# A change to a kernel

A Trainium2 kernel in Tile. Each change is traced through the code before it is run; then its result is given, and at the end why.

## The inputs

From the reference program:

~~~python
D_MODEL = 1024
BATCH = 1
SEQ = 1024
DEPTH = 1
HEAD_DIM = 64
BLOCK_Q = 128
N_SB_HEADS = 4
DIL_PATTERNS = ((128, 1), (512, 4), (2048, 16))
N_DIL_GROUPS = len(DIL_PATTERNS)
N_DIL_HEADS = 4
N_FOX_HEADS = 4
N_DIFF_HEADS = 4
DIFF_QK_DIM = HEAD_DIM // 2
N_BRANCH = 4
BRANCH_WIDTH = 4 * HEAD_DIM
D_FF = 4 * D_MODEL
RMS_EPS = 1e-6
N_ALIBI = N_DIL_GROUPS * N_DIL_HEADS + N_DIFF_HEADS
SB_W = N_SB_HEADS * HEAD_DIM
DIL_W = N_DIL_GROUPS * N_DIL_HEADS * HEAD_DIM
FOX_W = N_FOX_HEADS * HEAD_DIM
DIFF_QK_W = N_DIFF_HEADS * 2 * DIFF_QK_DIM
DIFF_V_W = N_DIFF_HEADS * HEAD_DIM
GATE_W = N_BRANCH * D_MODEL
SPLIT_SIZES = (SB_W,) * 3 + (DIL_W,) * 3 + (FOX_W,) * 3 + (N_FOX_HEADS,) + (DIFF_QK_W, DIFF_QK_W, DIFF_V_W) + (GATE_W,)
D_IN = sum(SPLIT_SIZES)
SPLIT_OFFSETS = tuple(sum(SPLIT_SIZES[:i + 1]) for i in range(len(SPLIT_SIZES) - 1))
kernel_name = 'hybrid_gated_four_mixer_decoder'
_drawn_inputs = setup_inputs
def setup_inputs(seed: int = 0) -> dict:
    key = jax.random.key(seed)
    ks = jax.random.split(key, 16)
    nrm = lambda k, shape, scale: jax.random.normal(k, shape, jnp.float32) * scale
    return {
        'x': nrm(ks[0], (BATCH, SEQ, D_MODEL), 1.0),
        'mix_norm_g': 1.0 + nrm(ks[1], (DEPTH, D_MODEL), 0.05),
        'w_in': nrm(ks[2], (DEPTH, D_MODEL, D_IN), D_MODEL ** -0.5),
        'b_forget': jax.random.uniform(ks[3], (DEPTH, N_FOX_HEADS), jnp.float32, 1.0, 4.0),
        'lambda_q1': nrm(ks[4], (DEPTH, DIFF_QK_DIM), 0.1),
        'lambda_k1': nrm(ks[5], (DEPTH, DIFF_QK_DIM), 0.1),
        'lambda_q2': nrm(ks[6], (DEPTH, DIFF_QK_DIM), 0.1),
        'lambda_k2': nrm(ks[7], (DEPTH, DIFF_QK_DIM), 0.1),
        'diff_norm_g': 1.0 + nrm(ks[8], (DEPTH, HEAD_DIM), 0.05),
        'w_branch': nrm(ks[9], (DEPTH, N_BRANCH, BRANCH_WIDTH, D_MODEL), BRANCH_WIDTH ** -0.5),
        'w_out': nrm(ks[10], (DEPTH, D_MODEL, D_MODEL), D_MODEL ** -0.5),
        'mlp_norm_g': 1.0 + nrm(ks[11], (DEPTH, D_MODEL), 0.05),
        'w_up': nrm(ks[12], (DEPTH, D_MODEL, D_FF), D_MODEL ** -0.5),
        'w_down': nrm(ks[13], (DEPTH, D_FF, D_MODEL), D_FF ** -0.5),
        'final_norm_g': 1.0 + nrm(ks[14], (D_MODEL,), 0.05),
    }
def setup_inputs(seed=0):
    import zlib
    import numpy as np
    out = dict(_drawn_inputs(seed))
    spreads = {}
    factors = {'lambda_k1': 3.351, 'lambda_q2': 6.506, 'lambda_k2': 6.227, 'diff_norm_g': 2.957}
    for name, (base, spread) in spreads.items():
        noise = np.random.default_rng([zlib.crc32(name.encode()), seed]).standard_normal(out[name].shape)
        drawn = base * np.exp(spread * noise) if base else spread * noise
        out[name] = __import__('jax').numpy.asarray(drawn.astype(out[name].dtype))
    for name, factor in factors.items():
        out[name] = (out[name] * factor).astype(out[name].dtype)
    return out
~~~

## The kernel

This version passes the check below. Parts that the changes do not touch are left out, as marked.

~~~python
import math
from contextlib import ExitStack
import numpy as np
import concourse.bass as bass
import concourse.tile as tile
from concourse import mybir
from concourse.masks import make_identity
from concourse._compat import with_exitstack
F32 = mybir.dt.float32
F32R = mybir.dt.float32r
BF16 = mybir.dt.bfloat16
I32 = mybir.dt.int32
# ... lines 13 to 15 left out
PSUM = bass.MemoryType.PSUM
DRAM = bass.MemoryType.DRAM
P = 128
T = 1024
D = 1024
NT = T // P
# ... lines 22 to 28 left out
DIF_Q, DIF_K, DIF_V = 3844, 4100, 4356
GATE = 4612
SLOPES = [float(np.float32(2.0 ** (-8.0 * j / 16))) for j in range(1, 17)]
DIL_SLOPES = (SLOPES[0:4], SLOPES[8:12], SLOPES[12:16])
# ... lines 33 to 42 stand in the diff
    ctx: ExitStack,
    tc: tile.TileContext,
    x: bass.AP,
    mix_norm_g: bass.AP,
# ... lines 47 to 61 left out
):
# ... lines 63 to 66 left out
    dram = ctx.enter_context(tc.tile_pool(name="dram", bufs=1, space=DRAM))
    const = ctx.enter_context(tc.tile_pool(name="const", bufs=1))
    wp = ctx.enter_context(tc.tile_pool(name="wp", bufs=1))
    small = ctx.enter_context(tc.tile_pool(name="small", bufs=1))
    ident = const.tile([P, P], F32, name="ident")
    make_identity(nc, ident)
    ident_b = const.tile([P, P], BF16, name="ident_b")
# ... lines 74 to 78 left out
    zero_col = const.tile([P, 1], F32, name="zero_col")
# ... lines 80 to 83 left out
    def nm(s):
        uid[0] += 1
        return f"{s}_{uid[0]}"
    def wpiece(src, shape):
        n = int(np.prod(shape))
        raw = wp.tile([P, 520], F32, tag="wr", bufs=NWR, name=nm("wr"))[:, :n]
        hi = wp.tile([P, 520], F32R, tag="wh", bufs=NWH, name=nm("wh"))[:, :n]
        lo = wp.tile([P, 520], F32R, tag="wl", bufs=NWH, name=nm("wl"))[:, :n]
        if len(shape) == 2:
            pat = "p (a b) -> p a b"
            nc.sync.dma_start(raw.rearrange(pat, a=shape[0]), src)
        else:
            pat = None
# ... lines 97 to 102 left out
    def wcols(w, off, n):
        kk = 512 // n if n <= 256 else 2
        kk = max(1, kk)
        res = []
# ... lines 107 to 113 left out
        for i, ((ah, al), (bh, bl)) in enumerate(pairs):
# ... lines 115 to 117 left out
    def evac_hi(o, i, scale=1.0):
        nc.scalar.activation(o, i, AF.Copy, scale=scale)
    def evac_lo(o, i, hi, scale=1.0):
# ... lines 121 to 130 left out
    def rms_rstd(xt, sq, n):
        ss = small.tile([P, 1], F32, tag="ss", bufs=4, name=nm("ss"))
        nc.scalar.activation(sq, xt, AF.Square, accum_out=ss)
        return rstd_of(ss, n)
    ys_d = [[dram.tile([P, T], F32, name=f"ys_{n}_{p}") for p in range(2)] for n in range(4)]
    dil_d = [[dram.tile([P, T], F32, name=f"dil_{g}_{p}") for p in range(2)] for g in range(3)]
# ... lines 137 to 139 left out
    cum_d = dram.tile([4, T], F32, name="cum")
    qk_d, v_d = {}, {}
    H = 512
    NH = NK // 2
    PRODUCTS = (("a11", "b11"), ("s2", "t2"), ("a12", "b21"), ("s1", "t1"), ("s3", "t3"), ("s4", "b22"),
# ... lines 145 to 149 left out
        o = [wp.tile([P, 520], F32R, tag=s, bufs=NWH, name=nm(s))[:, :H] for s in ("wh", "wl")]
# ... lines 151 to 153 left out
    hTp = hT_pool_c.enter_context(tc.tile_pool(name="hT", bufs=1, side="right", reuse_waits="tile"))
# ... lines 155 to 158 left out
    cq = small.tile([P, 4, NT], F32, name="cq")
# ... lines 160 to 164 left out
    with ExitStack() as pctx:
# ... lines 166 to 170 left out
        pr_ = pctx.enter_context(tc.tile_pool(name="pr", bufs=1, reuse_waits="tile"))
        def st_tile(n, dt=F32R):
            return pr_.tile([P, 2, H], dt, tag="st", bufs=5, name=nm(n))
        def v_out(key, b0, per, i, c0=0):
# ... lines 175 to 193 left out
        for key in ("fox", "dif", "dil0", "dil1", "dil2", "sb"):
            v_d[key] = [dram.tile([T, 4 * 64], F32, name=nm("v_d")) for _ in range(2)]
        with tc.tile_pool(name="p0", bufs=1, reuse_waits="tile") as p0:
# ... lines 197 to 243 left out
        pp = pctx.enter_context(tc.tile_pool(name="pp", bufs=1, reuse_waits="tile"))
        turn = [0]
# ... lines 246 to 255 left out
                        q = wp.tile([P, 520], F32, tag="wr", bufs=NWR, name=nm("wr"))[:, :H]
# ... lines 257 to 261 left out
        def seven(q, wide, out):
# ... lines 263 to 290 left out
            s1, s2 = [], []
            for s in lanes:
                s1.append(pp.tile([P, H], F32, tag="s", bufs=4, name=nm("s1")))
                s2.append(pp.tile([P, H], F32, tag="s", bufs=4, name=nm("s2")))
# ... lines 295 to 322 left out
        def out_qk(key, scale, dil):
            qk_d[key] = [dram.tile([2, P, T], F32, name=nm("qk_d")) for _ in range(2)]
            def f(c, th, lane, i):
                st = st_tile("qs")
                n = H // dil
                if dil == 1:
                    hi, lo, i_ = st[:, 0], st[:, 1], i
                else:
                    hi, lo = (st[:, s].rearrange("p (r n) -> p r n", r=dil) for s in range(2))
                    i_ = i.rearrange("p (n r) -> p r n", r=dil)
                sc = 1.0 if c else scale
                evac_hi(hi, i_, sc)
                evac_lo(lo, i_, hi, sc)
                d = qk_d[key][c]
                if dil == 1:
                    nc.scalar.dma_start(d[:, :, th * H:(th + 1) * H].rearrange("s p t -> p s t"), st.bitcast(F32))
                else:
                    for s, o in enumerate((hi, lo)):
                        nc.scalar.dma_start(
                            d[s].rearrange("p (r n) -> p r n", r=dil)[:, :, th * n:(th + 1) * n], o.bitcast(F32))
            return f
        def out_v(keys):
            def f(c, th, lane, i):
                v_out(keys[c], 4 * th + 2 * lane, 2, i)
            return f
        def out_gate(nds):
            def f(c, th, lane, i):
                if c == 0 and th == 0:
                    r = st_tile("gs", F32)[:, 0]
                    nc.scalar.copy(r, i)
                    i = r
                nc.scalar.dma_start(gl_d[nds[c]][:, th * H:(th + 1) * H], i)
            return f
        jobs = []
        for pr in range(2):
# ... lines 358 to 364 left out
        for name, qo, ko, scale in (("fox", FOX_Q, FOX_K, -0.125), ("sb", SB_Q, SB_K, 0.125)):
            for pr in range(2):
                jobs.append(((qo + pr * P, ko + pr * P), 0, out_qk((name, pr), scale, 1)))
        for _ in range(NG_PROJ):
            nds = (ahead.pop(0), ahead.pop(0))
            jobs.append(([gate_off(*nd) for nd in nds], 0, out_gate(nds)))
        nxt = load(jobs[0][0], jobs[0][1])
        for i, (offs, wide, out_) in enumerate(jobs):
            q = nxt
# ... lines 374 to 381 stand in the diff
        mask_sb = const.tile([P, P], BF16, name="mask_sb")
        nc.gpsimd.memset(mask_sb, 0.0)
        nc.gpsimd.affine_select(mask_sb, mask_sb, pattern=[[-1, P]], base=-1, channel_multiplier=1,
                                compare_op=ALU.is_ge, fill=-BIG)
        mask_fox = const.tile([P, P], BF16, name="mask_fox")
        nc.gpsimd.memset(mask_fox, 0.0)
        nc.gpsimd.affine_select(mask_fox, mask_fox, pattern=[[-1, P]], base=0, channel_multiplier=1,
                                compare_op=ALU.is_ge, fill=BIG)
        ones_blk_f = wp.tile([P, P], F32, tag="wr", bufs=NWR, name="ones_blk_f")
# ... lines 391 to 402 left out
        lam_in = wp.tile([P, 520], F32, tag="wr", bufs=NWR, name="lam_in")[:, :128].rearrange("p (a b) -> p a b", a=4)
# ... lines 404 to 412 left out
        neg_lam = const.tile([P, 1], F32, name="neg_lam")
# ... lines 414 to 421 left out
        dist = ap_.tile([P, T], F32, tag="s", bufs=NS, name="dist")
        nc.vector.tensor_copy(dist, di)
        nc.gpsimd.affine_select(dist, dist, pattern=[[-1, T]], base=896, channel_multiplier=1,
                                compare_op=ALU.is_ge, fill=BIG)
        dist_w = ap_.tile([P, 256], F32, name="dist_w")
        nc.gpsimd.affine_select(dist_w, dist[:, 768:1024], pattern=[[1, 256]], base=0, channel_multiplier=-1,
                                compare_op=ALU.is_ge, fill=BIG)
        dist_c = ap_.tile([P, P], F32, name="dist_c")
        par = ap_.tile([P, P], I32, tag="ptile", bufs=NPT, name="par")
# ... lines 431 to 476 stand in the diff
        def stat(n, w=1):
            return small.tile([P, w], F32, tag="st", bufs=24, name=nm(n))
        def qk_mm(ps, q, k, kl, qs, ks, stop=True):
            nc.tensor.matmul(ps, q[:, qs], k[:, ks], start=True, stop=False, skip_group_check=True)
            nc.tensor.matmul(ps, q[:, qs], kl[:, ks], start=False, stop=stop, skip_group_check=True)
        def pv(o_ps, groups):
            banks, cur, n = [], [], 0
            for g in groups:
                if n + len(g[2]) > 4:
                    banks.append(cur)
                    cur, n = [], 0
                cur.append(g)
                n += len(g[2])
            banks.append(cur)
            for bank in banks:
                n = sum(len(g[2]) for g in bank) * P
                ps = ps_t.tile([P, 512], F32, tag="t", name=nm("pt"))
                c = 0
                for g in bank:
                    for blk in g[2]:
                        nc.tensor.transpose(ps[:, c:c + P], blk, ident)
                        c += P
                hi = ap_.tile([P, 512], F32R, tag="ptile", bufs=NPT, name=nm("pth"))
                lo = ap_.tile([P, 512], F32R, tag="ptile", bufs=NPT, name=nm("ptl"))
                nc.scalar.copy(hi[:, :n], ps[:, :n])
                nc.vector.tensor_sub(lo[:, :n], ps[:, :n], hi[:, :n].bitcast(F32))
                c = 0
                for v, c0, blks, st, sp in bank:
                    w = len(blks) * P
                    nc.tensor.matmul(o_ps[:, c0:c0 + w], v, hi[:, c:c + w], start=st, stop=False,
                                     skip_group_check=True)
                    nc.tensor.matmul(o_ps[:, c0:c0 + w], v, lo[:, c:c + w], start=False, stop=sp,
                                     skip_group_check=True)
                    c += w
        def o_evac(o_ps, y, h, th, dil):
            tmp = ap_.tile([64, 512], F32, tag="ptile", bufs=NPT, name=nm("otmp"))
            nc.scalar.copy(tmp, o_ps[64:128])
            yr = y[64 * h:64 * h + 64]
            if dil == 1:
                nc.vector.tensor_add(yr[:, th * 512:(th + 1) * 512], o_ps[0:64], tmp)
            else:
                c = dil // 2
                yo = yr.rearrange("p (n r) -> p r n", r=dil)[:, th * c:(th + 1) * c, :]
                nc.vector.tensor_add(yo, o_ps[0:64].rearrange("p (r n) -> p r n", r=c),
                                     tmp.rearrange("p (r n) -> p r n", r=c))
        def chunks(w):
            if w <= 512:
# ... lines 524 to 534 stand in the diff
                else:
                    gr.append((v, c0, bl, kb == 0, False))
            pv(o_ps, gr)
        def y_tile():
            return ap_.tile([P, T], F32, tag="y", bufs=1, name=nm("y"))
        def gate_ahead(n, dm):
            ws = wcols(w_in, gate_off(n, dm), P)
            for th in range(2):
                sl = slice(th * 512, th * 512 + 512)
                ps = ps_lin.tile([P, 512], F32, tag="lin", name=nm("lg"))
                mm3(ps, [(ws[k], (hTh[:, k, sl], hTl[:, k, sl])) for k in range(NK)])
                g = wp.tile([P, 520], F32, tag="wr", bufs=NWR, name=nm("gs"))[:, :512]
# ... lines 547 to 581 stand in the diff
            fx = ap_.tile([P, 512], F32, tag="ptile", bufs=NPT, name="fx")
            t1, t2, t3, t4 = (fx[:, j * n:(j + 1) * n] for j in range(4))
            nc.scalar.activation(t1, f, AF.Abs)
            nc.scalar.activation(t1, t1, AF.Exp, scale=-1.0)
# ... lines 586 to 597 left out
            nc.vector.tensor_tensor_scan(cm, one_col[:n].to_broadcast([n, P]), ls, 0.0, op0=ALU.mult, op1=ALU.add)
            nc.tensor.matmul(ps[:n, P:P + 1], cmask, cm[:, P - 1:P], start=True, stop=True, skip_group_check=True)
            off = small.tile([n, 1], F32, name="off")
            nc.vector.tensor_copy(off, ps[:n, P:P + 1])
            nc.vector.tensor_scalar_add(cm, cm, off)
# ... lines 603 to 679 stand in the diff
                sl = slice(th * 512, th * 512 + 512)
                sq = s_tile("sq")[:, 0:512]
                sh = ap_.tile([P, 512], F32R, tag="ptile", bufs=NPT, name=nm("sh"))
                slo = ap_.tile([P, 512], F32R, tag="ptile", bufs=NPT, name=nm("slo"))
# ... lines 684 to 691 left out
                nc.scalar.activation(m, ps, AF.Identity, bias=eps_col)
                nc.scalar.activation(r0, m, AF.Ln)
                nc.scalar.activation(r0, r0, AF.Exp, scale=-0.5)
                nc.vector.tensor_mul(m, m, r0)
                nc.vector.tensor_mul(m, m, r0)
                nc.vector.tensor_scalar(m, m, -0.5, 1.5, op0=ALU.mult, op1=ALU.add)
# ... lines 698 to 744 stand in the diff
            sb = small.tile([64, P], F32, tag="stt", bufs=2, name=nm("stt"))
            nc.scalar.copy(sb, ps[:64, :P])
            nc.scalar.dma_start(st_d[g].rearrange("a h (b p) -> (a h b) p", p=P), sb)
        def dil_weights():
            raw, tok = s_tile("dwr")[0:32], s_tile("dwt")[0:32]
            mns, ls = [], []
            for kind, lst in ((0, mns), (1, ls)):
                for g, dil in enumerate(DILATION):
                    c = slice((3 * kind + g) * P, (3 * kind + g + 1) * P)
                    if g == 0:
                        nc.sync.dma_start(raw[:, c], st_d[g][kind].rearrange("h (b p) -> (h b) p", p=P))
                        lst.append(raw[:, c])
                        continue
                    for h in range(4):
                        nc.sync.dma_start(raw[8 * h:8 * h + 8, c].rearrange("b (r n) -> b r n", r=dil),
                                          st_d[g][kind][h].rearrange("(r b n) -> b r n", r=dil, b=NT))
                    nc.vector.tensor_copy(tok[:, c].rearrange("p (n r) -> p r n", r=dil),
                                          raw[:, c].rearrange("p (r n) -> p r n", r=dil))
                    lst.append(tok[:, c])
            mall = tok[:, 0:P]
            nc.vector.tensor_tensor(mall, mns[0], mns[1], op=ALU.min)
            nc.vector.tensor_tensor(mall, mall, mns[2], op=ALU.min)
            for g in range(3):
                nc.vector.tensor_sub(mns[g], mns[g], mall)
                nc.scalar.activation(mns[g], mns[g], AF.Exp, scale=-1.0)
                nc.vector.tensor_mul(ls[g], ls[g], mns[g])
            nc.vector.tensor_add(ls[0], ls[0], ls[1])
            nc.vector.tensor_add(ls[0], ls[0], ls[2])
            nc.vector.reciprocal(ls[1], ls[0])
            for g in range(3):
# ... lines 775 to 811 stand in the diff
            cur = nxt
            nxt = units[i + 1]() if i + 1 < len(units) else None
            cur()
            for _ in range(N_GATE[i]):
                gate_ahead(*ahead.pop(0))
        assert not ahead
    psA = ctx.enter_context(tc.tile_pool(name="psA", bufs=4, space=PSUM, reuse_waits="tile"))
    psB = ctx.enter_context(tc.tile_pool(name="psB", bufs=4, space=PSUM, reuse_waits="tile"))
    m_ctx = ctx.enter_context(ExitStack())
    hT_pool_c.close()
    mp = m_ctx.enter_context(tc.tile_pool(name="mp", bufs=1, reuse_waits="tile"))
    mh, ml = ([mp.tile([P, NK, 512], F32R, name=f"m{s}_{th}") for th in range(2)] for s in "hl")
    with tc.tile_pool(name="gate", bufs=1, reuse_waits="tile") as gp:
# ... lines 825 to 856 left out
        def gate(n, dm):
            res = []
            for th in range(2):
                sl = slice(th * 512, th * 512 + 512)
                sg = gp.tile([P, 512], F32, tag="sg", bufs=8, name=nm("sg"))
# ... lines 862 to 868 left out
        nxt = gate(*seq[0])
        for i, (n, dm) in enumerate(seq):
            if i % NK == 0:
                ys = split_y(n)
            if i % 2 == 0:
                dp = dm - dm % 2
                bh, bl = wpiece(w_branch[n, :, dp * P:(dp + 2) * P].rearrange("(k p) c -> p k c", p=P), (2, 256))
            sgs = nxt
            if i + 1 < len(seq):
                nxt = gate(*seq[i + 1])
            for th in range(2):
                sl = slice(th * 512, th * 512 + 512)
                sg = sgs[th]
# ... lines 882 to 889 left out
                add = (nc.vector, nc.gpsimd)[th].tensor_add
# ... lines 891 to 901 left out
    h2a = h2a_c.enter_context(tc.tile_pool(name="h2a", bufs=1, reuse_waits="tile", side="right"))
    rw_c = ctx.enter_context(ExitStack())
    rwp = rw_c.enter_context(tc.tile_pool(name="rwp", bufs=1, reuse_waits="tile", side="right"))
    x1_c = ctx.enter_context(ExitStack())
    x1p = x1_c.enter_context(tc.tile_pool(name="x1p", bufs=1, reuse_waits="tile", side="right"))
    tb = {i: [h2a.tile([P, NH, H], F32R, name=f"{i}{s}") for s in "hl"] for i in ("b11", "b21")}
# ... lines 908 to 917 left out
        ss = small.tile([P, 1], F32, tag="ss", bufs=4, name=nm("ss"))
# ... lines 919 to 946 left out
        res = {}
        for n, k0, c0 in (("a11", 0, 0), ("a12", NH, 0), ("a22", NH, P), ("a21", 0, P)):
            src = w_up[k0 * P:(k0 + NH) * P, j * 256 + c0:j * 256 + c0 + P].rearrange("(k p) c -> p k c", p=P)
            if j == 0:
                q = wp.tile([P, 520], F32, tag="wr", bufs=NWR, name=nm("wr"))[:, :H]
# ... lines 952 to 956 left out
    q0 = load_pair(0)
# ... lines 958 to 960 left out
    upt = up_c.enter_context(tc.tile_pool(name="upt", bufs=1, reuse_waits="tile"))
    tb["b22"] = [upt.tile([P, NH, H], F32R, name=f"b22{s}") for s in "hl"]
    for i, m in (("t2", mh[0]), ("t1", ml[0]), ("t3", mh[1]), ("t4", ml[1])):
        tb[i] = [m[:, 0:NH], m[:, NH:NK]]
# ... lines 965 to 988 left out
    up_ = up_c.enter_context(tc.tile_pool(name="up", bufs=1, reuse_waits="tile"))
# ... lines 990 to 1048 left out
    pre = ctx.enter_context(tc.tile_pool(name="pre", bufs=1, reuse_waits="tile", side="right"))
    dn = ctx.enter_context(tc.tile_pool(name="dn", bufs=1, reuse_waits="tile"))
# ... lines 1051 to 1056 left out
            o = wp.tile([P, 520], F32, tag="wr", bufs=NWR, name=nm("br"))[:, :H]
# ... lines 1058 to 1082 left out
        a_, b_ = PRODUCTS[n]
# ... lines 1084 to 1089 left out
    def down(n, key, last, apart=0):
# ... lines 1091 to 1115 left out
        ss = small.tile([P, 1], F32, tag="ss", bufs=4, name=nm("ss"))
# ... lines 1117 to 1134 left out
    for t, ps in down(0, "x", False):
# ... lines 1136 to 1138 left out
    for t, ps in down(5, "z", True):
        add(t, 1, ps)
    for t, ps in down(2, "x", True):
# ... lines 1142 to 1145 left out
    for t, ps in down(4, "w", False):
        add(t + NH, 1, ps)
        early(t, 0)
    for t, ps in down(1, "y", False):
        nc.vector.tensor_add(us[t], ps, us[t])
        nc.gpsimd.tensor_add(x2[t + NH][:, lo_], x2[t + NH][:, lo_], us[t])
    for t, ps in down(3, "y", True):
# ... lines 1153 to 1156 left out
    for t, ps in down(6, "w", True, APART):
# ... lines 1158 to 1162 left out
def kernel(**inputs):
# ... lines 1164 to 1170 left out
    for name in _INS:
        a = _np.ascontiguousarray(inputs[name])
        arrays[f"in_{name}_dram"] = a
        args.append(nc.dram_tensor(f"in_{name}_dram", a.shape, _mybir.dt.from_np(a.dtype), kind="ExternalInput").ap())
# ... lines 1175 to 1182 left out
~~~

## The check

Each version is built for the chip and then run in the instruction-level simulator with its race detector on. The run must end, and the outputs must be finite and agree with the reference within bounds. A version can fail by a data race, a semaphore race, a deadlock, NaN or inf, wrong values, a read of memory that it has not written, or a refusal by the build. The simulator fills memory that was never written with NaN and refuses most reads of bytes that still belong to an earlier tile. Tile gives a tile its slot at its first write; tiles of one tag take their slots in the order in which the code first writes them, while other ready work may be reordered; a deadlock over slots is found when the kernel is built.

## Change 1, to the kernel above

~~~diff
--- before.py
+++ after.py
@@ -33,10 +33,10 @@
 DIF_SLOPES = SLOPES[4:8]
 DILATION = (1, 4, 8)
 NG_PROJ = 5
-N_GATE = (2, 3, 2, 3, 1, 0, 1, 0, 1, 1, 1, 1, 3, 3)
+N_GATE = (2, 2, 2, 2, 1, 0, 1, 0, 1, 0, 1, 0, 1, 0, 1, 0, 1, 1, 1, 1, 2, 1, 1, 0)
 EVAC_LEAD = 1000
 ORDER_N = (3, 2, 1, 0)
-NWR, NWH, NS, NPT, NQK = 4, 4, 5, 6, 8
+NWR, NWH, NS, NPT, NK_, NQ_ = 4, 4, 10, 8, 4, 3
 LAM_INIT = 0.8 - 0.6 * math.exp(0.0)
 @with_exitstack
 def kernel_body(
@@ -374,8 +374,8 @@
             nxt = load(jobs[i + 1][0], jobs[i + 1][1]) if i + 1 < len(jobs) else None
             seven(q, wide, out_)
     with ExitStack() as actx:
-        ps_lin = actx.enter_context(tc.tile_pool(name="ps_lin", bufs=3, space=PSUM))
-        ps_sc = actx.enter_context(tc.tile_pool(name="ps_sc", bufs=2, space=PSUM))
+        ps_lin = actx.enter_context(tc.tile_pool(name="ps_lin", bufs=2, space=PSUM))
+        ps_sc = actx.enter_context(tc.tile_pool(name="ps_sc", bufs=3, space=PSUM))
         ps_t = actx.enter_context(tc.tile_pool(name="ps_t", bufs=2, space=PSUM))
         ps_o = actx.enter_context(tc.tile_pool(name="ps_o", bufs=1, space=PSUM))
         ap_ = actx.enter_context(tc.tile_pool(name="att", bufs=1, reuse_waits="tile"))
@@ -431,46 +431,45 @@
         nc.vector.tensor_scalar(par, di[:, 768:896], 1, None, op0=ALU.bitwise_and)
         nc.vector.tensor_copy(dist_c, par)
         nc.vector.scalar_tensor_tensor(dist_c, dist_c, BIG, dist[:, 896:1024], op0=ALU.mult, op1=ALU.add)
-        def qk_tile(n):
-            return ap_.tile([P, T], F32R, tag="qk", bufs=NQK, name=nm(n))
-        kls = [[ap_.tile([P, T], F32R, name=f"kl_{i}{h}") for h in range(2)] for i in range(2)]
-        for i in range(2):
-            for h in range(2):
-                nc.gpsimd.memset(kls[i][h][64:128].bitcast(F32), 0.0)
+        kls = [ap_.tile([P, T], F32R, name=f"kl_{i}") for i in range(2)]
+        for kl in kls:
+            nc.gpsimd.memset(kl[64:128].bitcast(F32), 0.0)
+        turn = [0]
         def get(o, i):
             nc.sync.dma_start(o.bitcast(F32), i)
-        def load_qk(key, turn):
-            qd, kd = qk_d[key]
-            qs, ks = [], []
-            for h in range(2):
-                r = slice(64 * h, 64 * h + 64)
-                q, k, kl = qk_tile("q"), qk_tile("k"), kls[turn % 2][h]
-                get(k[0:64], kd[0, r])
-                get(k[64:128], kd[0, r])
-                get(kl[0:64], kd[1, r])
-                get(q[0:64], qd[0, r])
-                get(q[64:128], qd[1, r])
-                qs.append(q)
-                ks.append(k)
-            return qs, ks, kls[turn % 2]
-        def load_dif(pr, h):
-            res = []
-            for d, pat in zip(qk_d["dif", pr], ((0, 1, 0, 1), (0, 0, 1, 1))):
-                ms = []
-                for c in range(2):
-                    m = qk_tile("dm")
-                    r = slice(64 * h + 32 * c, 64 * h + 32 * c + 32)
-                    for j in range(4):
-                        get(m[32 * j:32 * j + 32], d[pat[j], r])
-                    ms.append(m)
-                res.append(ms)
-            return res
-        def load_v(key, p, dil=1):
-            vt = ap_.tile([P, NT, 2, P], F32R, tag="v", bufs=2, name=nm("v"))
+        def k_tile():
+            return ap_.tile([P, T], F32R, tag="k", bufs=NK_, name=nm("k"))
+        def q_tile():
+            return ap_.tile([P, 512], F32R, tag="q", bufs=NQ_, name=nm("q"))
+        def load_k(key, h):
+            turn[0] += 1
+            kd = qk_d[key][1]
+            r = slice(64 * h, 64 * h + 64)
+            k, kl = k_tile(), kls[turn[0] % 2]
+            get(k[0:64], kd[0, r])
+            get(k[64:128], kd[0, r])
+            get(kl[0:64], kd[1, r])
+            return k, kl
+        def load_q(key, h, th):
+            q = q_tile()
+            for s in range(2):
+                get(q[64 * s:64 * s + 64], qk_d[key][0][s, 64 * h:64 * h + 64, th * H:(th + 1) * H])
+            return q
+        def load_dif(pr, h, c, th=None):
+            r = slice(64 * h + 32 * c, 64 * h + 32 * c + 32)
+            if th is None:
+                m, pat, d, ts_ = k_tile(), (0, 0, 1, 1), qk_d["dif", pr][1], slice(0, T)
+            else:
+                m, pat, d, ts_ = q_tile(), (0, 1, 0, 1), qk_d["dif", pr][0], slice(th * H, (th + 1) * H)
+            for j in range(4):
+                get(m[32 * j:32 * j + 32], d[pat[j], r, ts_])
+            return m
+        def load_v(key, p, h, dil=1):
+            vt = ap_.tile([P, NT, P], F32R, tag="v", bufs=2, name=nm("v"))
             m = T // dil // P
             for r in range(dil):
-                get(vt[:, r * m:(r + 1) * m].rearrange("p b h d -> p b (h d)"),
-                    v_d[key][p].rearrange("(b p r) c -> r p b c", r=dil, p=P)[r])
+                get(vt[:, r * m:(r + 1) * m],
+                    v_d[key][p].rearrange("(b p r) c -> r p b c", r=dil, p=P)[r, :, :, h * P:(h + 1) * P])
             return vt
         def s_tile(n):
             return ap_.tile([P, T + 8], F32, tag="s", bufs=NS, name=nm(n))
@@ -524,11 +523,11 @@
                 return [(0, w)]
             a = 512 if w - 512 >= 256 else 384
             return [(0, a), (a, w - a)]
-        def causal_pv(o_ps, vt, h, qt, ps_):
+        def causal_pv(o_ps, vt, qt, ps_):
             c0 = (qt % 2) * 256
             gr = []
             for kb in range(2 * qt + 2):
-                v = vt[:, kb, h]
+                v = vt[:, kb]
                 bl = [p[:, kb * P:(kb + 1) * P] for p in ps_]
                 if kb == 2 * qt + 1:
                     gr.append((v, c0 + P, bl[1:], False, True))
@@ -547,35 +546,37 @@
                 with tc.high_priority(offset=EVAC_LEAD):
                     nc.scalar.copy(g, ps)
                 nc.scalar.dma_start(gl_d[n, dm][:, th * 512:th * 512 + 512], g)
-        def attend_sb(pr, q, k, kl, vt):
-            y = y_tile()
-            for h in range(2):
-                for th in range(2):
-                    o_ps = ps_o.tile([P, 512], F32, tag="o", name=nm("o"))
-                    for qt in (2 * th, 2 * th + 1):
-                        rows = []
-                        for i in (2 * qt, 2 * qt + 1):
-                            w = (i + 1) * P
-                            sg, kp = s_tile("sg"), s_tile("kp")
-                            nc.gpsimd.memset(kp[:, w:w + 1], 1.0)
-                            ch = chunks(w)
-                            for c, n in ch:
-                                ps = ps_sc.tile([P, 512], F32, tag="sc", name=nm("sc"))[:, :n]
-                                last = c + n == w
-                                qk_mm(ps, q[h], k[h], kl[h], slice(i * P, i * P + P), slice(c, c + n), not last)
-                                if last:
-                                    nc.tensor.matmul(ps[:, n - P:n], ident_b, mask_sb, start=False, stop=True,
-                                                     skip_group_check=True)
-                                nc.scalar.activation(kp[:, c:c + n], ps, AF.Sigmoid, scale=-1.0)
-                                nc.scalar.activation(sg[:, c:c + n], ps, AF.Sigmoid)
-                            nc.vector.tensor_tensor_scan(kp[:, 0:w][:, ::-1], kp[:, 0:w][:, ::-1],
-                                                         zero_col.to_broadcast([P, w]), 1.0,
-                                                         op0=ALU.mult, op1=ALU.add)
-                            nc.vector.tensor_mul(sg[:, :w], sg[:, :w], kp[:, 1:w + 1])
-                            rows.append(sg)
-                        causal_pv(o_ps, vt, h, qt, rows)
-                    o_evac(o_ps, y, h, th, 1)
-            nc.scalar.dma_start(ys_d[0][pr], y)
+        def attend_sb(pr, h, q0, k, kl, vt, y):
+            q = q0
+            for th in range(2):
+                if th:
+                    q = load_q(("sb", pr), h, 1)
+                o_ps = ps_o.tile([P, 512], F32, tag="o", name=nm("o"))
+                for qt in (2 * th, 2 * th + 1):
+                    rows = []
+                    for i in (2 * qt, 2 * qt + 1):
+                        w = (i + 1) * P
+                        sg, kp = s_tile("sg"), s_tile("kp")
+                        nc.gpsimd.memset(kp[:, w:w + 1], 1.0)
+                        ch = chunks(w)
+                        for c, n in ch:
+                            ps = ps_sc.tile([P, 512], F32, tag="sc", name=nm("sc"))[:, :n]
+                            last = c + n == w
+                            qk_mm(ps, q, k, kl, slice(i % 4 * P, i % 4 * P + P), slice(c, c + n), not last)
+                            if last:
+                                nc.tensor.matmul(ps[:, n - P:n], ident_b, mask_sb, start=False, stop=True,
+                                                 skip_group_check=True)
+                            nc.scalar.activation(kp[:, c:c + n], ps, AF.Sigmoid, scale=-1.0)
+                            nc.scalar.activation(sg[:, c:c + n], ps, AF.Sigmoid)
+                        nc.vector.tensor_tensor_scan(kp[:, 0:w][:, ::-1], kp[:, 0:w][:, ::-1],
+                                                     zero_col.to_broadcast([P, w]), 1.0,
+                                                     op0=ALU.mult, op1=ALU.add)
+                        nc.vector.tensor_mul(sg[:, :w], sg[:, :w], kp[:, 1:w + 1])
+                        rows.append(sg)
+                    causal_pv(o_ps, vt, qt, rows)
+                o_evac(o_ps, y, h, th, 1)
+            if h:
+                nc.scalar.dma_start(ys_d[0][pr], y)
         def fox_cum(fl, cq):
             n = 32
             f = fl.rearrange("p h b -> p (h b)")
@@ -603,77 +604,80 @@
             nc.scalar.dma_start(cum_d.rearrange("h (b p) -> (h b) p", p=P), cm)
             nc.tensor.transpose(ps[:, 256:256 + n], cm, ident[:n, :n])
             nc.vector.tensor_scalar_mul(cq.rearrange("p h b -> p (h b)"), ps[:, 256:256 + n], -1.0)
-        def attend_fox(pr, q, k, kl, vt, cq):
-            y = y_tile()
-            for h in range(2):
-                hh = 2 * pr + h
-                row = ap_.tile([P, T], F32, tag="s", bufs=NS, name=nm("cr"))
-                nc.sync.dma_start(row, cum_d[hh:hh + 1, :].to_broadcast([P, T]))
-                for th in range(2):
-                    o_ps = ps_o.tile([P, 512], F32, tag="o", name=nm("o"))
-                    for qt in (2 * th, 2 * th + 1):
-                        rows = []
-                        for i in (2 * qt, 2 * qt + 1):
-                            w = (i + 1) * P
+        def attend_fox(pr, h, q0, k, kl, vt, y):
+            q = q0
+            hh = 2 * pr + h
+            row = ap_.tile([P, T], F32, tag="s", bufs=NS, name=nm("cr"))
+            nc.sync.dma_start(row, cum_d[hh:hh + 1, :].to_broadcast([P, T]))
+            for th in range(2):
+                if th:
+                    q = load_q(("fox", pr), h, 1)
+                o_ps = ps_o.tile([P, 512], F32, tag="o", name=nm("o"))
+                for qt in (2 * th, 2 * th + 1):
+                    rows = []
+                    for i in (2 * qt, 2 * qt + 1):
+                        w = (i + 1) * P
+                        s = s_tile("s")
+                        mn = stat("mn", 2)
+                        nc.gpsimd.tensor_scalar(s[:, :w], row[:, :w], 1.0, cq[:, hh, i:i + 1],
+                                                op0=ALU.mult, op1=ALU.add)
+                        for ci, (c, n) in enumerate(chunks(w)):
+                            ps = ps_sc.tile([P, 512], F32, tag="sc", name=nm("sc"))[:, :n]
+                            last = c + n == w
+                            qk_mm(ps, q, k, kl, slice(i % 4 * P, i % 4 * P + P), slice(c, c + n), not last)
+                            if last:
+                                nc.tensor.matmul(ps[:, n - P:n], ident_b, mask_fox, start=False, stop=True,
+                                                 skip_group_check=True)
+                            nc.vector.tensor_tensor_reduce(s[:, c:c + n], ps, s[:, c:c + n], 1.0,
+                                                           3e38 if ci == 0 else mn[:, 0:1],
+                                                           op0=ALU.add, op1=ALU.min, accum_out=mn[:, ci:ci + 1])
+                        l, r = stat("l"), stat("r")
+                        nc.scalar.activation(s[:, :w], s[:, :w], AF.Exp, scale=-1.0, bias=mn[:, ci:ci + 1],
+                                             accum_out=l)
+                        nc.vector.reciprocal(r, l)
+                        nc.gpsimd.tensor_scalar(s[:, :w], s[:, :w], r, 1.0, op0=ALU.mult, op1=ALU.mult)
+                        rows.append(s)
+                    causal_pv(o_ps, vt, qt, rows)
+                o_evac(o_ps, y, h, th, 1)
+            if h:
+                nc.scalar.dma_start(ys_d[2][pr], y)
+        def attend_diff(pr, h, qs, ks, vt, y):
+            bias = ap_.tile([P, T], F32, tag="s", bufs=NS, name=nm("tb"))
+            nc.vector.tensor_scalar_mul(bias, dist, DIF_SLOPES[2 * pr + h])
+            for th in range(2):
+                if th:
+                    qs = [load_dif(pr, h, c, 1) for c in range(2)]
+                o_ps = ps_o.tile([P, 512], F32, tag="o", name=nm("o"))
+                for qt in (2 * th, 2 * th + 1):
+                    rows = []
+                    for i in (2 * qt, 2 * qt + 1):
+                        w = (i + 1) * P
+                        b0 = 896 - i * P
+                        ss, rr = [], []
+                        for c2 in range(2):
+                            q, k = qs[c2], ks[c2]
                             s = s_tile("s")
                             mn = stat("mn", 2)
-                            nc.gpsimd.tensor_scalar(s[:, :w], row[:, :w], 1.0, cq[:, hh, i:i + 1],
-                                                    op0=ALU.mult, op1=ALU.add)
                             for ci, (c, n) in enumerate(chunks(w)):
                                 ps = ps_sc.tile([P, 512], F32, tag="sc", name=nm("sc"))[:, :n]
-                                last = c + n == w
-                                qk_mm(ps, q[h], k[h], kl[h], slice(i * P, i * P + P), slice(c, c + n), not last)
-                                if last:
-                                    nc.tensor.matmul(ps[:, n - P:n], ident_b, mask_fox, start=False, stop=True,
-                                                     skip_group_check=True)
-                                nc.vector.tensor_tensor_reduce(s[:, c:c + n], ps, s[:, c:c + n], 1.0,
+                                nc.tensor.matmul(ps, q[:, i % 4 * P:i % 4 * P + P], k[:, c:c + n], start=True, stop=True)
+                                nc.vector.tensor_tensor_reduce(s[:, c:c + n], ps, bias[:, b0 + c:b0 + c + n], 1.0,
                                                                3e38 if ci == 0 else mn[:, 0:1],
-                                                               op0=ALU.add, op1=ALU.min, accum_out=mn[:, ci:ci + 1])
+                                                               op0=ALU.add, op1=ALU.min,
+                                                               accum_out=mn[:, ci:ci + 1])
                             l, r = stat("l"), stat("r")
-                            nc.scalar.activation(s[:, :w], s[:, :w], AF.Exp, scale=-1.0, bias=mn[:, ci:ci + 1],
-                                                 accum_out=l)
+                            nc.scalar.activation(s[:, :w], s[:, :w], AF.Exp, scale=-1.0,
+                                                 bias=mn[:, ci:ci + 1], accum_out=l)
                             nc.vector.reciprocal(r, l)
-                            nc.gpsimd.tensor_scalar(s[:, :w], s[:, :w], r, 1.0, op0=ALU.mult, op1=ALU.mult)
-                            rows.append(s)
-                        causal_pv(o_ps, vt, h, qt, rows)
-                    o_evac(o_ps, y, h, th, 1)
-            nc.scalar.dma_start(ys_d[2][pr], y)
-        def attend_diff(pr, h, qs, ks, vt, y):
-            for h in (h,):
-                bias = ap_.tile([P, T], F32, tag="s", bufs=NS, name=nm("tb"))
-                nc.vector.tensor_scalar_mul(bias, dist, DIF_SLOPES[2 * pr + h])
-                for th in range(2):
-                    o_ps = ps_o.tile([P, 512], F32, tag="o", name=nm("o"))
-                    for qt in (2 * th, 2 * th + 1):
-                        rows = []
-                        for i in (2 * qt, 2 * qt + 1):
-                            w = (i + 1) * P
-                            b0 = 896 - i * P
-                            ss, rr = [], []
-                            for c2 in range(2):
-                                q, k = qs[c2], ks[c2]
-                                s = s_tile("s")
-                                mn = stat("mn", 2)
-                                for ci, (c, n) in enumerate(chunks(w)):
-                                    ps = ps_sc.tile([P, 512], F32, tag="sc", name=nm("sc"))[:, :n]
-                                    nc.tensor.matmul(ps, q[:, i * P:i * P + P], k[:, c:c + n], start=True, stop=True)
-                                    nc.vector.tensor_tensor_reduce(s[:, c:c + n], ps, bias[:, b0 + c:b0 + c + n], 1.0,
-                                                                   3e38 if ci == 0 else mn[:, 0:1],
-                                                                   op0=ALU.add, op1=ALU.min,
-                                                                   accum_out=mn[:, ci:ci + 1])
-                                l, r = stat("l"), stat("r")
-                                nc.scalar.activation(s[:, :w], s[:, :w], AF.Exp, scale=-1.0,
-                                                     bias=mn[:, ci:ci + 1], accum_out=l)
-                                nc.vector.reciprocal(r, l)
-                                ss.append(s)
-                                rr.append(r)
-                            nc.gpsimd.tensor_scalar(ss[1][:, :w], ss[1][:, :w], rr[1], neg_lam,
-                                                    op0=ALU.mult, op1=ALU.mult)
-                            nc.vector.scalar_tensor_tensor(ss[0][:, :w], ss[0][:, :w], rr[0], ss[1][:, :w],
-                                                           op0=ALU.mult, op1=ALU.add)
-                            rows.append(ss[0])
-                        causal_pv(o_ps, vt, h, qt, rows)
-                    o_evac(o_ps, y, h, th, 1)
+                            ss.append(s)
+                            rr.append(r)
+                        nc.gpsimd.tensor_scalar(ss[1][:, :w], ss[1][:, :w], rr[1], neg_lam,
+                                                op0=ALU.mult, op1=ALU.mult)
+                        nc.vector.scalar_tensor_tensor(ss[0][:, :w], ss[0][:, :w], rr[0], ss[1][:, :w],
+                                                       op0=ALU.mult, op1=ALU.add)
+                        rows.append(ss[0])
+                    causal_pv(o_ps, vt, qt, rows)
+                o_evac(o_ps, y, h, th, 1)
             if h == 0:
                 return
             for th in range(2):
@@ -698,47 +702,49 @@
                 nc.vector.tensor_mul(m, m, r0)
                 nc.vector.scalar_tensor_tensor(y[:, sl], y[:, sl], dg_col, m, op0=ALU.mult, op1=ALU.mult)
             nc.scalar.dma_start(ys_d[3][pr], y)
-        def attend_dil(g, pr, q, k, kl, vt, mnl):
+        def attend_dil(g, pr, h, q0, k, kl, vt, mnl, y):
             dil = DILATION[g]
-            y = y_tile()
-            for h in range(2):
-                hh = 2 * pr + h
-                slope = DIL_SLOPES[g][hh] * dil
-                wd = P if g == 2 else 256
-                bias = ap_.tile([P, 256], F32, tag="dbias", bufs=2, name=nm("db"))[:, :wd]
-                nc.vector.tensor_scalar_mul(bias, dist_c if g == 2 else dist_w, slope)
-                for th in range(2):
-                    o_ps = ps_o.tile([P, 512], F32, tag="o", name=nm("o"))
-                    for qt in (2 * th, 2 * th + 1):
-                        s2 = s_tile("s")
-                        c0 = (qt % 2) * 256
-                        bl = []
-                        for j in range(2):
-                            i = 2 * qt + j
-                            if g == 2 or (g == 0 and i == 0) or (g == 1 and j == 0):
-                                n = P
-                            else:
-                                n = 256
-                            k0 = (i + 1) * P - n
-                            s = s2[:, j * 256:j * 256 + n]
-                            ps = ps_sc.tile([P, 512], F32, tag="sc", name=nm("sc"))[:, :n]
-                            qk_mm(ps, q[h], k[h], kl[h], slice(i * P, i * P + P), slice(k0, k0 + n))
-                            mn, l = mnl[:, 0, hh, i:i + 1], mnl[:, 1, hh, i:i + 1]
-                            nc.vector.tensor_tensor_reduce(s, ps, bias[:, wd - n:wd], 1.0, 3e38,
-                                                           op0=ALU.add, op1=ALU.min, accum_out=mn)
-                            nc.scalar.activation(s, s, AF.Exp, scale=-1.0, bias=mn, accum_out=l)
-                            bl.append([s[:, c * P:(c + 1) * P] for c in range(n // P)])
-                        i = 2 * qt
-                        if g == 2:
-                            gr = [(vt[:, i, h], c0, bl[0], True, True), (vt[:, i + 1, h], c0 + P, bl[1], True, True)]
+            q = q0
+            hh = 2 * pr + h
+            slope = DIL_SLOPES[g][hh] * dil
+            wd = P if g == 2 else 256
+            bias = ap_.tile([P, 256], F32, tag="dbias", bufs=2, name=nm("db"))[:, :wd]
+            nc.vector.tensor_scalar_mul(bias, dist_c if g == 2 else dist_w, slope)
+            for th in range(2):
+                if th:
+                    q = load_q((f"dil{g}", pr), h, 1)
+                o_ps = ps_o.tile([P, 512], F32, tag="o", name=nm("o"))
+                for qt in (2 * th, 2 * th + 1):
+                    s2 = s_tile("s")
+                    c0 = (qt % 2) * 256
+                    bl = []
+                    for j in range(2):
+                        i = 2 * qt + j
+                        if g == 2 or (g == 0 and i == 0) or (g == 1 and j == 0):
+                            n = P
                         else:
-                            gr = [(vt[:, i, h], c0, [bl[0][-1], bl[1][0]], True, False)]
-                            if len(bl[0]) > 1:
-                                gr.append((vt[:, i - 1, h], c0, [bl[0][0]], False, False))
-                            gr.append((vt[:, i + 1, h], c0 + P, [bl[1][1]], False, True))
-                        pv(o_ps, gr)
-                    o_evac(o_ps, y, h, th, dil)
-            nc.scalar.dma_start(dil_d[g][pr], y)
+                            n = 256
+                        k0 = (i + 1) * P - n
+                        s = s2[:, j * 256:j * 256 + n]
+                        ps = ps_sc.tile([P, 512], F32, tag="sc", name=nm("sc"))[:, :n]
+                        qk_mm(ps, q, k, kl, slice(i % 4 * P, i % 4 * P + P), slice(k0, k0 + n))
+                        mn, l = mnl[:, 0, hh, i:i + 1], mnl[:, 1, hh, i:i + 1]
+                        nc.vector.tensor_tensor_reduce(s, ps, bias[:, wd - n:wd], 1.0, 3e38,
+                                                       op0=ALU.add, op1=ALU.min, accum_out=mn)
+                        nc.scalar.activation(s, s, AF.Exp, scale=-1.0, bias=mn, accum_out=l)
+                        bl.append([s[:, c * P:(c + 1) * P] for c in range(n // P)])
+                    i = 2 * qt
+                    if g == 2:
+                        gr = [(vt[:, i], c0, bl[0], True, True), (vt[:, i + 1], c0 + P, bl[1], True, True)]
+                    else:
+                        gr = [(vt[:, i], c0, [bl[0][-1], bl[1][0]], True, False)]
+                        if len(bl[0]) > 1:
+                            gr.append((vt[:, i - 1], c0, [bl[0][0]], False, False))
+                        gr.append((vt[:, i + 1], c0 + P, [bl[1][1]], False, True))
+                    pv(o_ps, gr)
+                o_evac(o_ps, y, h, th, dil)
+            if h:
+                nc.scalar.dma_start(dil_d[g][pr], y)
         def dil_stats(g, mnl):
             ps = ps_t.tile([P, 512], F32, tag="t", name=nm("stp"))
             nc.tensor.transpose(ps[:64, :P], mnl.rearrange("p a h b -> p (a h b)"), ident)
@@ -775,37 +781,40 @@
                 nc.vector.tensor_mul(mns[g], mns[g], ls[1])
                 nc.scalar.dma_start(dw_d[g].rearrange("h (b p) -> (h b) p", p=P), mns[g])
         state = {}
+        def y_of(h):
+            if h == 0:
+                state["y"] = y_tile()
+            return state["y"]
         def unit_diff(pr, h):
-            if h == 0:
-                state["v"] = load_v("dif", pr)
-            v = state["v"]
-            qs, ks = load_dif(pr, h)
-            def a_():
-                if h == 0:
-                    state["yd"] = y_tile()
-                attend_diff(pr, h, qs, ks, v, state["yd"])
-            return a_
-        def unit_dil(g, pr):
-            if pr == 0:
+            ks = [load_dif(pr, h, c) for c in range(2)]
+            qs = [load_dif(pr, h, c, 0) for c in range(2)]
+            v = load_v("dif", pr, h)
+            return lambda: attend_diff(pr, h, qs, ks, v, y_of(h))
+        def unit_dil(g, pr, h):
+            if (pr, h) == (0, 0):
                 state["mnl"] = small.tile([P, 2, 4, NT], F32, tag="mnl", bufs=2, name=nm("mnl"))
             mnl = state["mnl"]
-            v = load_v(f"dil{g}", pr, DILATION[g])
-            q, k, kl = load_qk((f"dil{g}", pr), pr)
+            key = (f"dil{g}", pr)
+            k, kl = load_k(key, h)
+            q = load_q(key, h, 0)
+            v = load_v(f"dil{g}", pr, h, DILATION[g])
             def a_():
-                attend_dil(g, pr, q, k, kl, v, mnl)
-                if pr == 1:
+                attend_dil(g, pr, h, q, k, kl, v, mnl, y_of(h))
+                if (pr, h) == (1, 1):
                     dil_stats(g, mnl)
-                if (g, pr) == (2, 1):
-                    dil_weights()
+                    if g == 2:
+                        dil_weights()
             return a_
-        def unit_causal(key, f, pr, *a):
-            v = load_v(key, pr)
-            q, k, kl = load_qk((key, pr), pr)
-            return lambda: f(pr, q, k, kl, v, *a)
-        units = [lambda pr=pr, h=h: unit_diff(pr, h) for pr in range(2) for h in range(2)]
-        units += [lambda pr=pr, g=g: unit_dil(g, pr) for g in range(3) for pr in range(2)]
-        units += [lambda pr=pr: unit_causal("fox", attend_fox, pr, cq) for pr in range(2)]
-        units += [lambda pr=pr: unit_causal("sb", attend_sb, pr) for pr in range(2)]
+        def unit_causal(name, f, pr, h):
+            k, kl = load_k((name, pr), h)
+            q = load_q((name, pr), h, 0)
+            v = load_v(name, pr, h)
+            return lambda: f(pr, h, q, k, kl, v, y_of(h))
+        heads = [(pr, h) for pr in range(2) for h in range(2)]
+        units = [lambda a=a: unit_diff(*a) for a in heads]
+        units += [lambda a=a, g=g: unit_dil(g, *a) for g in range(3) for a in heads]
+        units += [lambda a=a: unit_causal("fox", attend_fox, *a) for a in heads]
+        units += [lambda a=a: unit_causal("sb", attend_sb, *a) for a in heads]
         nxt = units[0]()
         fox_cum(fl, cq)
         for i in range(len(units)):
~~~

### Trace

1. The diff, in order.
 - Constants: `N_GATE` gets 24 entries. `NS` goes 5 to 10 and `NPT` 6 to 8. `NQK` becomes `NK_` = 4 and `NQ_` = 3.
 - PSUM pools: `ps_lin` 3 to 2 bufs, `ps_sc` 2 to 3.
 - Loads: tag "qk" splits into "k" ([P, 1024]) and "q" ([P, 512], one half of the queries). `kls` shrinks to two tiles picked by `turn[0] % 2`. `load_v` fetches one head.
 - `causal_pv` indexes `vt[:, kb]`.
 - `attend_sb`, `attend_fox`, `attend_diff` and `attend_dil` take one head, load the second query half when `th` is 1, and use `i % 4 * P` as the query slice.
 - Units: one per head, with `y_of(h)` sharing `y` between two heads.

2. `N_GATE` against units and gates. Units: 4 diff, 3 × 4 dil, 4 fox, 4 sb, so 24, matching 24 entries. Sum: 8 + 2 + 2 + 2 + 4 + 4 = 22. The old tuple sums to 2+3+2+3+1+0+1+0+1+1+1+1+3+3 = 22 as well. `assert not ahead` therefore sees the same number of pops.

3. Space. PSUM: 2 + 3 + 2 + 1 = 8 banks of [P, 512] F32, which the Trainium skill's PSUM page gives as the whole of PSUM. SBUF per partition, changed tags only. Old: qk 32768, kl 16384, v 16384, s 5 × 4128 = 20640, ptile 12288, total 98464. New: k 16384, q 6144, kl 8192, v 8192, s 41280, ptile 16384, total 96576. The pool shrinks, so space closes.

4. Do the narrowed indices hit the right data? `q` for `th` holds columns `th*512` to `th*512+511` of the stored queries. For i = 0, 3, 4, 7 the slices start at 0, 384, 0, 384, and i ≥ 4 occurs only with `th` = 1, after the reload. `v_d` has 256 columns and head h takes `h * P:(h + 1) * P`, the half formerly reached as `vt[:, kb, h]`. For dil 8, m = 1 and r runs 0 to 7, filling all 8 blocks. The indices agree.

5. `kl` rows. Rows 64 to 127 of both tiles are zeroed by `nc.gpsimd.memset(kl[64:128].bitcast(F32), 0.0)`, and `load_k` writes rows 0 to 63. `turn[0]` alternates 1, 0, 1, so the prefetched unit uses the other tile from the running one. The rewrite two units on is a tracked write after read. No unwritten bytes here.

6. `y`, one buffer. `y_of(0)` is evaluated when the lambda runs inside `cur()`, not at prefetch, so head 0 creates the tile, head 1 reuses it, and the store follows `if h:`. For diff the store comes after `if h == 0: return`. Rows 0 to 63 and 64 to 127 are both written before the store. This closes.

7. Tag "k", 4 slots. A diff unit writes two `k` tiles at load. With `nxt = units[i + 1]()` ahead of `cur()`, units 0 and 1 hold 2 + 2 = 4. Unit 2's pair is first written after unit 0's attend in code order and takes unit 0's slots. No excess.

8. Tag "v", 2 slots: one tile per unit, current plus next, so 2. Tag "s", 10 slots: diff holds `bias` plus four per `qt`, at most two groups overlapping, and the tail's `sq` comes after. Older tiles release as `pv` finishes, with no later dependency. This also closes.

9. Tag "q", 3 slots. Does the half load inside `attend_diff` fit beside the prefetch? The first-write order follows the code.
 - `nxt = units[0]()`: `qs = [load_dif(pr, h, c, 0) for c in range(2)]` writes a, b for unit 0.
 - Loop i = 0: `nxt = units[i + 1]()` runs unit 1's loads, writing c, d.
 - `cur()` for unit 0, `th` = 1: `qs = [load_dif(pr, h, c, 1) for c in range(2)]` writes e, f.

 The order is a, b, c, d, e, f. Slots: a, b, c take all three. d waits for a, whose last readers are unit 0's `th` = 0 matmuls. Those need only a, b and unit 0's keys, so a is released and d gets the slot. b is released the same way and e takes its slot. The slots now hold c, d, e, and f needs one of them.

10. Can any of c, d, e be released without f? e is `qs[0]` for `th` = 1, read at i = 4, 5, 6, 7. At i = 4 the `c2` loop reads e and then f, so e's last read, at i = 7, comes in code after reads of f at i = 4. The score tiles take tag "sc" in code order: the i = 4, `c2` = 1 matmul `nc.tensor.matmul(ps, q[:, i % 4 * P:i % 4 * P + P], k[:, c:c + n], ...)` is the first writer of its tile, and later "sc" tiles may not be first written before it. That write needs f, so e cannot finish.

11. Can c or d be released early by reordering unit 1 ahead? c and d are read by unit 1's `th` = 0 matmuls, whose "sc" tiles come in code after all of unit 0's `th` = 1 "sc" tiles. Tag order keeps them behind the matmul that reads f. The "s" tag gives a second chain: unit 1's `bias` and `s` tiles follow unit 0's. So f waits for c, d or e, and each waits for a matmul behind f's own. The cycle closes on itself.

12. Could e or f merge with an earlier tile? `q_tile()` makes a new tile at each call, and `NQ_` is the literal 3. `reuse_waits="tile"` is an option of the pool whose effect is not printed, yet it adds no slot: four live tiles (c, d, e, f) against three remain.

13. Other units, for comparison. Dil, fox and sb use one `q` per half: next unit's one, the current first half and the current second half make 3, and the first half is released before the second is needed. Three slots fit there, so the shortage is peculiar to diff units, which come first in `units`.

14. Remaining places. `causal_pv` calls pass `vt`, `qt`, `rows`, matching the new signature. `cq` is read by closure in `attend_fox`, while `fox_cum(fl, cq)` is still called before the loop. The `dil_stats` and `dil_weights` conditions select the last head of each group and of group 2. No further fault appears.

15. Weighing. Indices, space, `y` and the `kl` zeros hold. The "q" tag in unit 0's second half needs a fourth slot that can come free only after work queued behind it. The count does not depend on timing or data, and a cycle over slots is met at build, before any value is computed. The forecast is a deadlock.

Verdict before the run: it deadlocks (chance of passing: 4 in 100).

### Result

The version deadlocked.

~~~text
DeadlockException: Deadlock detected!
Tile db_1496_7084 (needed by I-7085, InstTensorScalarPtr from kernel.py::712) is waiting for a slot of tag 'dbias' of pool 'att' (bufs=2); all of that tag's slots are held by db_1419_6767, db_1462_6959.
Tile q_853_4884 (needed by I-4885, InstDMACopy from kernel.py::439) is waiting for a slot of tag 'q' of pool 'att' (bufs=3); all of that tag's slots are held by q_796_4743, q_797_4748, q_852_4879.
Tile k_945_5224 (needed by I-5225, InstDMACopy from kernel.py::439) is waiting for a slot of tag 'k' of pool 'att' (bufs=4); all of that tag's slots are held by k_789_4688, k_790_4693, k_794_4733, k_795_4738.
Tile v_949_5244 (needed by I-5245, InstDMACopy from kernel.py::439) is waiting for a slot of tag 'v' of pool 'att' (bufs=2); all of that tag's slots are held by v_793_4708, v_798_4753.
Tile wh_2627_11596 (needed by I-11599, InstTensorScalarPtr from kernel.py::98) is waiting for a slot of tag 'wh' of pool 'wp' (bufs=4); all of that tag's slots are held by wh_2575_11376, wh_2586_11426, wh_2597_11476, wh_2608_11526.
Tile wr_2698_11903 (needed by I-11906, InstDMACopy from kernel.py::94) is waiting for a slot of tag 'wr' of pool 'wp' (bufs=4); all of that tag's slots are held by wr_2626_11595, wr_2637_11649, wr_2648_11703, wr_2659_11757.
If the tiles on a line above must be live at the same time, raise bufs= for their tag or give some of them another tag.
  line 1187, in kernel: with _tile.TileContext(nc, schedule_with_timeline_sim=True) as tc:
~~~

## Trying a fix

Step 9 of the trace found this fault. In the line for q_853_4884, that tile is f; its three holders q_796_4743, q_797_4748 and q_852_4879 are c, d and e under `NQ_` = 3. A repair must supply a fourth "q" slot.

~~~diff
--- before.py
+++ after.py
@@ -37,5 +37,5 @@
 EVAC_LEAD = 1000
 ORDER_N = (3, 2, 1, 0)
-NWR, NWH, NS, NPT, NK_, NQ_ = 4, 4, 10, 8, 4, 3
+NWR, NWH, NS, NPT, NK_, NQ_ = 4, 4, 10, 8, 4, 4
 LAM_INIT = 0.8 - 0.6 * math.exp(0.0)
 @with_exitstack
~~~

With four slots, c and d keep two while e and f take those of a and b, whose readers need nothing later, so the matmul that reads f can run. Unit 2's pair then follows e and f. The slot adds 2048 bytes per partition: 96576 becomes 98624, which is 160 above the old 98464. The free room is not printed, so a refusal for space is the main risk; a hidden second cycle seems unlikely. Chance of passing: 87 in 100.

The patched version passed the check.

The run confirms that four "q" slots break the cycle and that 98624 bytes fit, so the forecast's space risk did not occur; the patched version was not run on a chip. The patch cures the fault for the check and gives up 2048 bytes per partition, but no overlap and no part of the change. No hidden second fault showed. A fourth slot is not the only possible repair, so "must" above is too strong. By the same count, three slots would do if unit 1's pair were first written after e and f, which would put off part of the prefetch; that was not run.

## Why change 1 failed

The rule that decides the case is the check's: Tile gives a tile its slot at its first write, and tiles of one tag are first written in code order. Before the change, each diff unit loaded four full-length tiles into `NQK` = 8 slots at its start. Two units filled them exactly, and no "qk" load stood inside an attend function.

On a chip. The build stops while the instructions are being ordered, so no program exists and nothing reaches a chip.

The trace in hindsight. Steps 9 to 11 decided it, and they hold. Step 8's count for tag "s" leaves out `dist`, which has that tag and is read at the start of each diff unit; with it the count is 1 + 1 + 8 = 10, still within `NS`. The recounts of 22 gates and of 98464 and 96576 bytes hold as well. The result agrees with step 12's point that `reuse_waits="tile"` adds no slot. The trace named no second fault, and the patched version keeps `NK_` = 4 and `NS` = 10 of steps 7 and 8.

To carry over. When a load moves from a unit's start into its middle while the next unit is prefetched, list the tag's tiles in first-write order. Count the prefetched tiles plus the mid-unit ones that are live together against `bufs`.
